# Moving four gate tiles from the rwkv_pre block into the doubling levels of rwkv_pairs, with the staging buffers, semaphores and arena layout that go with it

A Trainium2 kernel in raw Bass, reviewed for correctness before it was run.

## The reference

~~~python
import math, functools
import jax, jax.numpy as jnp
from jax import lax
import numpy as np
D_MODEL = 1024
BATCH = 1
SEQ = 256
DEPTH = 1
DEC_BATCH = 8
DEC_SEQ = 8
PAST_LEN = 2048
PAGE_SIZE = 128
N_META = 16
HEAD_DIM = 64
A_WIDTH = D_MODEL // 2
A_HEADS = A_WIDTH // HEAD_DIM
B_WIDTH = D_MODEL // 2
B_HEADS = B_WIDTH // HEAD_DIM
W_LORA = 64
A_LORA = 64
G_LORA = 128
A_PROJ = 3 * A_WIDTH + W_LORA + A_LORA + G_LORA
B_PROJ = 3 * B_WIDTH + B_HEADS
P_TOTAL = A_PROJ + B_PROJ + 2 * D_MODEL
N_GROUPS = 4
EXP_PER_GROUP = 8
N_EXPERTS = N_GROUPS * EXP_PER_GROUP
TOP_K_IN_GROUP = 2
EXPERT_FF = D_MODEL // 4
Q_BLOCK = 128
RMS_EPS = 1e-6
GN_EPS = 64e-5
NEG_INF = -1e30
kernel_name = 'rwkv7_fox_gated_hier_moe_step'
def rms_norm(x, w):
    xf = x.astype(jnp.float32)
    y = xf * lax.rsqrt(jnp.mean(xf * xf, axis=-1, keepdims=True) + RMS_EPS)
    return (y * w.astype(jnp.float32)).astype(x.dtype)
def rwkv_scan(s0, r, w, k, v, kk, a):
    tm = lambda u: jnp.moveaxis(u.astype(jnp.float32), 1, 0)
    xs = (tm(r), tm(w), tm(k), tm(v), tm(kk), tm(kk * a))
    def step(s, inp):
        r_t, w_t, k_t, v_t, kk_t, b_t = inp
        sa = jnp.einsum('bhvk,bhk->bhv', s, kk_t)
        s = s * w_t[:, :, None, :] - sa[..., None] * b_t[:, :, None, :] + v_t[..., None] * k_t[:, :, None, :]
        return s, jnp.einsum('bhvk,bhk->bhv', s, r_t)
    s_fin, o = lax.scan(step, s0.astype(jnp.float32), xs)
    return s_fin, jnp.moveaxis(o, 0, 1)
def rwkv_branch(za, shift0, s0, p):
    b, t, _ = za.shape
    za_prev = jnp.concatenate([shift0[:, None, :].astype(za.dtype), za[:, :-1]], axis=1)
    zs = za + (za_prev - za) * p['mu']
    i1, i2, i3 = A_WIDTH, 2 * A_WIDTH, 3 * A_WIDTH
    i4 = i3 + W_LORA
    i5 = i4 + A_LORA
    r, k, v = zs[..., :i1], zs[..., i1:i2], zs[..., i2:i3]
    wl, al, gl = zs[..., i3:i4], zs[..., i4:i5], zs[..., i5:]
    log_w = -math.exp(-0.5) * jax.nn.sigmoid((p['w0'] + jnp.tanh(wl) @ p['w2']).astype(jnp.float32))
    a = jax.nn.sigmoid((p['a0'] + al @ p['a2']).astype(jnp.float32))
    g = (jax.nn.sigmoid(gl) @ p['g2']).astype(jnp.float32)
    heads = lambda u: u.astype(jnp.float32).reshape(b, t, A_HEADS, HEAD_DIM)
    kk = heads(k * p['k_k'])
    kk = kk * lax.rsqrt(jnp.maximum(jnp.sum(kk * kk, axis=-1, keepdims=True), 1e-24))
    k_mod = k.astype(jnp.float32) * (1.0 + (a - 1.0) * p['k_a'].astype(jnp.float32))
    rh, kh, vh, ah, wh = heads(r), heads(k_mod), heads(v), heads(a), jnp.exp(heads(log_w))
    s_fin, o = rwkv_scan(s0, rh, wh, kh, vh, kk, ah)
    mean = jnp.mean(o, axis=-1, keepdims=True)
    var = jnp.mean(jnp.square(o - mean), axis=-1, keepdims=True)
    o = (o - mean) * lax.rsqrt(var + GN_EPS)
    o = o * p['lnx_w'].astype(jnp.float32).reshape(A_HEADS, HEAD_DIM) + p['lnx_b'].astype(jnp.float32).reshape(A_HEADS, HEAD_DIM)
    bonus = jnp.sum(rh * kh * p['r_k'].astype(jnp.float32), axis=-1, keepdims=True) * vh
    out = ((o + bonus).reshape(b, t, A_WIDTH) * g).astype(za.dtype)
    return out, s_fin, za[:, -1]
def fox_features(zb, f_bias, q_norm, k_norm):
    b, t, _ = zb.shape
    heads = lambda u: u.reshape(b, t, B_HEADS, HEAD_DIM)
    q = rms_norm(heads(zb[..., :B_WIDTH]), q_norm)
    k = rms_norm(heads(zb[..., B_WIDTH:2 * B_WIDTH]), k_norm)
    v = heads(zb[..., 2 * B_WIDTH:3 * B_WIDTH])
    log_f = jax.nn.log_sigmoid((zb[..., 3 * B_WIDTH:] + f_bias).astype(jnp.float32))
    return q, k, v, log_f
def fox_attend(q, c_q, pos_q, k, v, c_k, pos_k):
    s = jnp.einsum('bqhd,bkhd->bhqk', q.astype(jnp.float32), k.astype(jnp.float32)) * (HEAD_DIM ** -0.5)
    s = s + jnp.swapaxes(c_q, 1, 2)[:, :, :, None] - jnp.swapaxes(c_k, 1, 2)[:, :, None, :]
    s = jnp.where(pos_k[None, :] <= pos_q[:, None], s, NEG_INF)
    pr = jax.nn.softmax(s, axis=-1)
    return jnp.einsum('bhqk,bkhd->bqhd', pr, v.astype(jnp.float32))
def fox_prompt(q, k, v, log_f):
    b, L = q.shape[0], q.shape[1]
    c = jnp.cumsum(log_f, axis=1)
    pos = jnp.arange(L)
    o_meta = fox_attend(q[:, :N_META], c[:, :N_META], pos[:N_META],
                        k[:, :N_META], v[:, :N_META], c[:, :N_META], pos[:N_META])
    n_blk = (L - N_META) // Q_BLOCK
    def one_block(i):
        start = N_META + i * Q_BLOCK
        qb = lax.dynamic_slice_in_dim(q, start, Q_BLOCK, axis=1)
        cb = lax.dynamic_slice_in_dim(c, start, Q_BLOCK, axis=1)
        return fox_attend(qb, cb, start + jnp.arange(Q_BLOCK), k, v, c, pos)
    o_blk = lax.map(one_block, jnp.arange(n_blk))
    o_real = jnp.moveaxis(o_blk, 0, 1).reshape(b, n_blk * Q_BLOCK, B_HEADS, HEAD_DIM)
    return jnp.concatenate([o_meta, o_real], axis=1)
def fox_sample(q, k, v, log_f, k_past, v_past, lf_past):
    past, t = k_past.shape[1], q.shape[1]
    lf_past = lf_past.astype(jnp.float32)
    r_past = lax.cumsum(lf_past, axis=1, reverse=True) - lf_past
    c_new = jnp.cumsum(log_f, axis=1)
    keys = jnp.concatenate([k_past, k.astype(k_past.dtype)], axis=1)
    vals = jnp.concatenate([v_past, v.astype(v_past.dtype)], axis=1)
    c_k = jnp.concatenate([-r_past, c_new], axis=1)
    return fox_attend(q, c_new, past + jnp.arange(t), keys, vals, c_k, jnp.arange(past + t))
def token_mixer(h, shift0, s0, attend, p):
    xn = rms_norm(h, p['ln1'])
    z = xn @ p['w_in']
    c1 = A_PROJ
    c2 = c1 + B_PROJ
    c3 = c2 + D_MODEL
    za, zb, ga, gb = z[..., :c1], z[..., c1:c2], z[..., c2:c3], z[..., c3:]
    oa, s_new, shift_new = rwkv_branch(za, shift0, s0, p)
    q, k, v, log_f = fox_features(zb, p['f_bias'], p['q_norm'], p['k_norm'])
    ob = attend(q, k, v, log_f)
    b, t, _ = h.shape
    ob = ob.reshape(b, t, B_WIDTH).astype(h.dtype)
    merged = jax.nn.sigmoid(ga) * (oa @ p['proj_a']) + jax.nn.sigmoid(gb) * (ob @ p['proj_b'])
    return (merged @ p['w_out']).astype(h.dtype), (k, v, log_f, s_new, shift_new)
def hier_moe(x, router_grp, router_exp, w1, w3, w2):
    shp = x.shape
    xt = x.reshape(-1, D_MODEL)
    n_tok = xt.shape[0]
    grp_prob = jax.nn.softmax((xt @ router_grp).astype(jnp.float32), axis=-1)
    gp, gi = lax.top_k(grp_prob, 1)
    exp_logits = (xt @ router_exp).astype(jnp.float32).reshape(n_tok, N_GROUPS, EXP_PER_GROUP)
    sel = jnp.take_along_axis(exp_logits, gi[:, :, None], axis=1)[:, 0]
    ev, ei = lax.top_k(sel, TOP_K_IN_GROUP)
    ew = jax.nn.softmax(ev, axis=-1) * gp
    eid = gi * EXP_PER_GROUP + ei
    combine = jnp.sum(jax.nn.one_hot(eid, N_EXPERTS, dtype=jnp.float32) * ew[..., None], axis=1)
    y = jnp.zeros((n_tok, D_MODEL), jnp.float32)
    for e in range(N_EXPERTS):
        hid = jax.nn.silu(xt @ w1[e]) * (xt @ w3[e])
        y = y + combine[:, e:e + 1] * (hid @ w2[e]).astype(jnp.float32)
    return y.astype(x.dtype).reshape(shp)
def setup_inputs(seed: int = 0) -> dict:
    key = jax.random.key(seed)
    keys = list(jax.random.split(key, 48))
    f32 = jnp.float32
    def nrm(shape, scale):
        return jax.random.normal(keys.pop(), shape, f32) * scale
    def gain(shape):
        return 1.0 + nrm(shape, 0.02)
    n_pages = PAST_LEN // PAGE_SIZE
    n_used = DEC_BATCH * n_pages
    n_phys = n_used + max(1, n_used // 4)
    f_center = jnp.linspace(1.0, 4.0, B_HEADS).astype(f32)
    inp = {}
    inp['x_prompt'] = nrm((BATCH, SEQ, D_MODEL), 1.0)
    inp['x_sample'] = nrm((DEC_BATCH, DEC_SEQ, D_MODEL), 1.0)
    inp['cache_k'] = nrm((DEPTH, n_phys, PAGE_SIZE, B_HEADS, HEAD_DIM), 1.0)
    inp['cache_v'] = nrm((DEPTH, n_phys, PAGE_SIZE, B_HEADS, HEAD_DIM), 1.0)
    inp['cache_logf'] = jax.nn.log_sigmoid(f_center + nrm((DEPTH, n_phys, PAGE_SIZE, B_HEADS), 1.0))
    inp['state_rwkv'] = nrm((DEPTH, DEC_BATCH, A_HEADS, HEAD_DIM, HEAD_DIM), 0.3)
    inp['state_shift'] = nrm((DEPTH, DEC_BATCH, A_PROJ), 1.0)
    inp['page_table'] = jax.random.permutation(keys.pop(), n_phys)[:n_used].reshape(DEC_BATCH, n_pages).astype(jnp.int32)
    inp['meta_tokens'] = nrm((N_META, D_MODEL), 1.0)
    inp['ln1_w'] = gain((DEPTH, D_MODEL))
    inp['w_in'] = nrm((DEPTH, D_MODEL, P_TOTAL), D_MODEL ** -0.5)
    inp['rwkv_mu'] = jax.random.uniform(keys.pop(), (DEPTH, A_PROJ), f32)
    inp['rwkv_w0'] = nrm((DEPTH, A_WIDTH), 0.5)
    inp['rwkv_w2'] = nrm((DEPTH, W_LORA, A_WIDTH), 0.5 * W_LORA ** -0.5)
    inp['rwkv_a0'] = nrm((DEPTH, A_WIDTH), 0.1)
    inp['rwkv_a2'] = nrm((DEPTH, A_LORA, A_WIDTH), 0.5 * A_LORA ** -0.5)
    inp['rwkv_g2'] = nrm((DEPTH, G_LORA, A_WIDTH), G_LORA ** -0.5)
    inp['rwkv_k_k'] = 0.85 + nrm((DEPTH, A_WIDTH), 0.05)
    inp['rwkv_k_a'] = 1.0 + nrm((DEPTH, A_WIDTH), 0.05)
    inp['rwkv_r_k'] = nrm((DEPTH, A_HEADS, HEAD_DIM), 0.1)
    inp['rwkv_lnx_w'] = gain((DEPTH, A_WIDTH))
    inp['rwkv_lnx_b'] = nrm((DEPTH, A_WIDTH), 0.02)
    inp['fox_q_norm'] = gain((DEPTH, HEAD_DIM))
    inp['fox_k_norm'] = gain((DEPTH, HEAD_DIM))
    inp['fox_f_bias'] = f_center + nrm((DEPTH, B_HEADS), 0.05)
    inp['proj_a'] = nrm((DEPTH, A_WIDTH, D_MODEL), A_WIDTH ** -0.5)
    inp['proj_b'] = nrm((DEPTH, B_WIDTH, D_MODEL), B_WIDTH ** -0.5)
    inp['w_out'] = nrm((DEPTH, D_MODEL, D_MODEL), D_MODEL ** -0.5)
    inp['ln2_w'] = gain((DEPTH, D_MODEL))
    inp['router_grp'] = nrm((DEPTH, D_MODEL, N_GROUPS), D_MODEL ** -0.5)
    inp['router_exp'] = nrm((DEPTH, D_MODEL, N_EXPERTS), D_MODEL ** -0.5)
    inp['exp_w1'] = nrm((DEPTH, N_EXPERTS, D_MODEL, EXPERT_FF), D_MODEL ** -0.5)
    inp['exp_w3'] = nrm((DEPTH, N_EXPERTS, D_MODEL, EXPERT_FF), D_MODEL ** -0.5)
    inp['exp_w2'] = nrm((DEPTH, N_EXPERTS, EXPERT_FF, D_MODEL), EXPERT_FF ** -0.5)
    inp['ln_f'] = gain((D_MODEL,))
    return inp
def reference(x_prompt, x_sample, cache_k, cache_v, cache_logf, state_rwkv, state_shift, page_table,
              meta_tokens, ln1_w, w_in, rwkv_mu, rwkv_w0, rwkv_w2, rwkv_a0, rwkv_a2, rwkv_g2,
              rwkv_k_k, rwkv_k_a, rwkv_r_k, rwkv_lnx_w, rwkv_lnx_b, fox_q_norm, fox_k_norm, fox_f_bias,
              proj_a, proj_b, w_out, ln2_w, router_grp, router_exp, exp_w1, exp_w3, exp_w2, ln_f):
    b_p = x_prompt.shape[0]
    b_s = x_sample.shape[0]
    n_pages = page_table.shape[1]
    past = n_pages * PAGE_SIZE
    meta = jnp.broadcast_to(meta_tokens[None].astype(x_prompt.dtype), (b_p, N_META, D_MODEL))
    hp = jnp.concatenate([meta, x_prompt], axis=1)
    hs = x_sample
    out_p = ([], [], [], [], [])
    out_s = ([], [], [], [], [])
    for l in range(DEPTH):
        p = {'ln1': ln1_w[l], 'w_in': w_in[l], 'mu': rwkv_mu[l], 'w0': rwkv_w0[l], 'w2': rwkv_w2[l],
             'a0': rwkv_a0[l], 'a2': rwkv_a2[l], 'g2': rwkv_g2[l], 'k_k': rwkv_k_k[l], 'k_a': rwkv_k_a[l],
             'r_k': rwkv_r_k[l], 'lnx_w': rwkv_lnx_w[l], 'lnx_b': rwkv_lnx_b[l], 'q_norm': fox_q_norm[l],
             'k_norm': fox_k_norm[l], 'f_bias': fox_f_bias[l], 'proj_a': proj_a[l], 'proj_b': proj_b[l],
             'w_out': w_out[l]}
        shift0 = jnp.zeros((b_p, A_PROJ), hp.dtype)
        s0 = jnp.zeros((b_p, A_HEADS, HEAD_DIM, HEAD_DIM), jnp.float32)
        mix_p, st_p = token_mixer(hp, shift0, s0, fox_prompt, p)
        hp = hp + mix_p
        k_past = cache_k[l][page_table].reshape(b_s, past, B_HEADS, HEAD_DIM)
        v_past = cache_v[l][page_table].reshape(b_s, past, B_HEADS, HEAD_DIM)
        lf_past = cache_logf[l][page_table].reshape(b_s, past, B_HEADS)
        attend_s = functools.partial(fox_sample, k_past=k_past, v_past=v_past, lf_past=lf_past)
        mix_s, st_s = token_mixer(hs, state_shift[l], state_rwkv[l], attend_s, p)
        hs = hs + mix_s
        for lst, arr in zip(out_p, st_p):
            lst.append(arr)
        for lst, arr in zip(out_s, st_s):
            lst.append(arr)
        if l == DEPTH - 1:
            hp = hp[:, N_META:]
        hp = hp + hier_moe(rms_norm(hp, ln2_w[l]), router_grp[l], router_exp[l], exp_w1[l], exp_w3[l], exp_w2[l])
        hs = hs + hier_moe(rms_norm(hs, ln2_w[l]), router_grp[l], router_exp[l], exp_w1[l], exp_w3[l], exp_w2[l])
    y_prompt = rms_norm(hp, ln_f)
    y_sample = rms_norm(hs, ln_f)
    k_p, v_p, lf_p, rw_p, sh_p = (jnp.stack(a, axis=0) for a in out_p)
    k_s, v_s, lf_s, rw_s, sh_s = (jnp.stack(a, axis=0) for a in out_s)
    return (y_prompt, y_sample, k_p, v_p, lf_p, rw_p, sh_p, k_s, v_s, lf_s, rw_s, sh_s)
_drawn_inputs = setup_inputs
def setup_inputs(seed=0):
    import zlib
    import numpy as np
    out = dict(_drawn_inputs(seed))
    spreads = {}
    factors = {'rwkv_k_k': 17.218,
     'rwkv_lnx_w': 8.0,
     'rwkv_lnx_b': 16.571,
     'fox_q_norm': 33.203,
     'ln_f': 7.503,
     'ln2_w': 4.8}
    for name, (base, spread) in spreads.items():
        noise = np.random.default_rng([zlib.crc32(name.encode()), seed]).standard_normal(out[name].shape)
        drawn = base * np.exp(spread * noise) if base else spread * noise
        out[name] = __import__('jax').numpy.asarray(drawn.astype(out[name].dtype))
    for name, factor in factors.items():
        out[name] = (out[name] * factor).astype(out[name].dtype)
    return out
~~~

## The kernel before

This version passed the check below.

Parts that the change does not touch are left out, as marked.

~~~python
import math
import concourse.bass as bass
from concourse import mybir
from contextlib import ExitStack
DM, SEQ, NMETA, HD = 1024, 256, 16, 64
DB, DS = 8, 8
PAGE, NPAGES = 128, 16
AW = BW = DM // 2
NH = AW // HD
NPAIR = NH // 2
LORA, GL = 64, 128
AP_ = 3 * AW + 2 * LORA + GL
NG, EPG, FF = 4, 8, 256
NE = NG * EPG
LP = NMETA + SEQ
NS = DB * DS
T = LP + NS
P = 128
KT = DM // P
ROWS = [P, P, T - 2 * P]
NT = len(ROWS)
ATILES = AP_ // P
ZC = 1 + LP + DB * (1 + DS)
TW = NT * P
CH = 32
LAST = LP % CH
NCH = LP // CH + 1
DECAY = math.exp(-0.5)
RMS_EPS, GN_EPS, NEG = 1e-6, 64e-5, -1e30
SLOTS, SLOT = 8, 2048
CAP = 32
QE = P // CAP
NQD = NE // QE
MAXOV = 2 * (T - NMETA) // (CAP + 1)
MU, W0, A0, KK, KA, RK, LNW, LNB = (0, ATILES, ATILES + 4, ATILES + 8, ATILES + 12, ATILES + 16,
                                    ATILES + 20, ATILES + 24)
NPRM = ATILES + 28
# ... lines 38 to 47 left out
class Space:
    def __init__(self, tensor, lo, hi):
        self.t, self.at, self.hi = tensor, lo, hi
    def __call__(self, *shape, parts=P):
        n = math.prod(shape)
        assert self.at + n <= self.hi, (self.at, n, self.hi)
        v = self.t[0:parts, self.at:self.at + n]
        self.at += n
# ... lines 56 to 63 left out
def build(nc, A, O):
    f32, i32 = mybir.dt.float32, mybir.dt.int32
    ALU, ACT, AX = mybir.AluOpType, mybir.ActivationFunctionType, mybir.AxisListType
# ... lines 67 to 69 left out
    def S(name):
        if name not in sems:
            sems[name] = nc.alloc_semaphore(name=name)
# ... lines 73 to 77 left out
    with ctx:
        NF = 53000
        arena = ctx.enter_context(nc.sbuf_tensor("arena", [P, NF], f32))
        pt_row = ctx.enter_context(nc.sbuf_tensor("pt_row", [1, DB * NPAGES], i32))
        pt_col = ctx.enter_context(nc.sbuf_tensor("pt_col", [P, 1], i32))
        bank = [ctx.enter_context(nc.psum_tensor(f"bank{i}", [P, 512], f32)) for i in range(8)]
# ... lines 84 to 127 left out
        cn_tm = sp1(NH)
        cn8 = sp1(DB, NH, parts=DS)
        shift_out = sp1(AP_, parts=1 + DB)
        lft = sp1(4, NT, NH)
        junk = xn
        ss, ms, rt, rstd = (small[:, i * NT:(i + 1) * NT] for i in range(4))
        s16 = [sp1(NT, 2 * NH) for _ in range(4)]
        sq = xt
        spf = Space(arena, mark_xn, mark_xn + NT * DM)
        fp, fpT = spf(2, 3, P), spf(2, 3, P)
        fm, fmT = spf(LP), spf(NT, P)
        qm = spf(NPAIR, 2 * NMETA)
        selm = spf(P, parts=NH)
        rep16 = spf(P, parts=NMETA)
        fnm, fsum, frs = (spf(2, 2) for _ in range(3))
        mnm, msum, mrs = (spf(1) for _ in range(3))
        UNITS = [(g, e) for g in range(NPAIR) for e in range(2)]
        NU = len(UNITS)
        vcol = lambda h: slice(2 * BW + h * HD, 2 * BW + (h + 1) * HD)
        PW = [P, P, NMETA]
        f_st, f_si = (sp1(NT, P) for _ in range(2))
        cmg = sp1(P // DS)
        A_vs = O["v_s"].rearrange("(b t) n -> b t n", t=DS)
        def page_numbers(sp, s, b):
            return [sp.value_load(pt_row[0:1, bass.ds(b * NPAGES + 4 * (s % 4) + n, 1)], min_val=0,
                                  max_val=A["ck"].shape[0] - 1) for n in range(4)]
        def load_pages(sp, s, pages):
            src = A["ck"] if s < 4 else A["cv"]
            for n in range(4):
                sp.dma_start(slot[s][:, n * BW:(n + 1) * BW],
                             src[bass.ds(pages[n], 1)].rearrange("a p n -> (a p) n")).then_inc(full[s], 16)
        gates_dram = nc.dram_tensor("gates_dram", (2 * (DM // P), P, T), f32, kind="Internal").ap()
        NGT = 2 * (DM // P)
        GT_PRE, GT_PAIRS = 10, 12
        stage = [arena[:, NF - (2 - i) * T:NF - (1 - i) * T] for i in range(2)]
        def merge_load(n):
            return A["w_proj"][n] if n < 4 else A["w_out"][n - 4]
        def gate_mm(pe, j, b, ks):
            n, a = divmod(j, 2)
            if a == 0 and ks[0] == 0:
                pe.wait_ge(full[n], first_fill[n])
            w = slot[n].rearrange("p (k a n) -> p k a n", k=KT, a=2)
            for k in ks:
                mm = nc.tensor.matmul(bank[b][:, 0:T], w[:, k, a, :], xnT[:, k, :], start=(k == 0), stop=(k == KT - 1))
            return mm
        def expert_load(sp, q, part, j):
            s = QE * part + j
            sp.dma_start(wslot[s], A["w_exp"][QE * q + j, part]).then_inc(full[s], 16)
        zslots = [(0, 1), (2, 3), (4, 5)]
        aslots = [6, 7, 0, 1, 2, 3, 4]
        first_fill = [16 * (2 + (s in aslots)) if s < 6 else 32 for s in range(SLOTS)]
        with nc.Block("proj") as block:
            @block.sync
            def _(sp):
                sp.dma_start(xt[0:NMETA, 0, :], A["meta"]).then_inc(S("x_in0"), 16)
                sp.dma_start(xt[NMETA:P, 0, :], A["xp"][0:P - NMETA, :]).then_inc(S("x_in0"), 16)
                sp.dma_start(xt[:, 1, :], A["xp"][P - NMETA:2 * P - NMETA, :]).then_inc(S("x_in1"), 16)
                sp.dma_start(xt[0:NMETA, 2, :], A["xp"][2 * P - NMETA:SEQ, :]).then_inc(S("x_in2"), 16)
                sp.dma_start(xt[NMETA:ROWS[2], 2, :], A["xs"]).then_inc(S("x_in2"), 16)
                sp.dma_start(lnb, ln_row[0, :].partition_broadcast(P)).then_inc(S("ln_in"), 16)
                for c, pair in enumerate(zslots):
                    for half, s in enumerate(pair):
                        sp.dma_start(slot[s], A["w_zb"][c, half]).then_inc(full[s], 16)
                for c, s in enumerate(aslots):
                    if s < 6:
                        sp.wait_ge(S("zb_ps"), 3 * (s // 2) + 3)
                    sp.dma_start(slot[s], A["w_za"][c]).then_inc(full[s], 16)
# ... lines 195 to 500 left out
            def _(dve):
# ... lines 502 to 572 left out
                for u in range(NU):
# ... lines 574 to 579 left out
                    dve.sem_inc(S("fnm_ready"), 1)
                    if u and u % 2 == 0:
                        dve.wait_ge(S("fo_ps"), u)
                        nc.vector.tensor_copy(obT[:, u // 2 - 1, 0:2 * P], bank[6 + (u // 2 - 1) % 2][:, 0:2 * P])\
# ... lines 584 to 619 left out
        DIFF = {12: 0, 13: 1, 4: 2, 5: 3, 6: 4, 7: 5, 0: 6, 1: 7, 2: 8, 3: 9, 8: 10, 9: 11, 10: 12, 11: 13}
# ... lines 621 to 629 left out
        AL, BE, KA_, RH, VV = range(5)
# ... lines 631 to 636 left out
        with nc.Block("rwkv_pre") as block:
            @block.sync
            def _(sp):
                sp.dma_start(lora, A["lora"]).then_inc(S("lora_in"), 16)
                for j in range(GT_PRE):
                    sp.wait_ge(S("gt_sb"), j + 1)
                    sp.dma_start(gates_dram[j], stage[j % 2]).then_inc(S(f"gt_out{j % 2}"), 16)
                    if j % 2:
                        s = j // 2
                        load_pages(sp, s, page_numbers(sp, s, 0))
                for i in range(2):
                    sp.wait_ge(S(f"gt_out{i}"), 16 * (GT_PRE // 2))
            @block.gpsimd
            def _(pool):
# ... lines 651 to 668 left out
            def _(pe):
                def gate_tile(j):
                    if j >= 2:
                        pe.wait_ge(S("gt_sb"), j - 1)
                    gate_mm(pe, j, 6 + j % 2, range(KT)).then_inc(S("gt_ps"), 1)
                gate_tile(0)
                pe.wait_ge(S("lora_in"), 16)
# ... lines 676 to 706 left out
                for g in range(NPAIR):
                    if g >= 2:
                        pe.wait_ge(S("kk_done"), g - 1)
                    nc.tensor.matmul(bank[(5, 0, 1, 2)[g]][:, 0:T], headones, pex[:, g, :], start=True, stop=True)\
                        .then_inc(S("bon_ps"), 1)
                for j in range(5, GT_PRE):
                    gate_tile(j)
            @block.scalar
            def _(act):
                def gate_out(j):
                    act.wait_ge(S("gt_ps"), j + 1)
                    if j >= 2:
                        act.wait_ge(S(f"gt_out{j % 2}"), 16 * (j // 2))
                    nc.scalar.activation(stage[j % 2], bank[6 + j % 2][:, 0:T], ACT.Copy).then_inc(S("gt_sb"), 1)
                act.wait_ge(S("z12_ready"), 2)
                nc.scalar.activation(thw[0:LORA, :], z12[0:LORA, :], ACT.Tanh).then_inc(S("th_ready"), 1)
                nc.scalar.activation(sgl, z13, ACT.Sigmoid).then_inc(S("sgl_ready"), 1)
                gate_out(0)
                for g in range(NPAIR):
                    act.wait_ge(S("w_ps"), g + 1)
# ... lines 727 to 738 left out
                mm.then_inc(S("kkr_ready"), 1)
                gate_out(1)
                for g in range(NPAIR):
                    act.wait_ge(S("g_ps"), g + 1)
                    nc.scalar.activation(gate[:, g, :], bank[2 + g][:, 0:T], ACT.Copy).then_inc(S("gate_sb"), 1)
                act.wait_ge(S("kn_ready"), 1)
                nc.scalar.activation(kn8, kn8, ACT.Sqrt).then_inc(S("kn_rt"), 1)
                gate_out(2)
                gate_out(3)
                act.wait_ge(S("cs_ready"), 1)
                act.wait_ge(S("rkk_ready"), 1)
                nc.scalar.activation(pin, cs, ACT.Exp, scale=DECAY).then_inc(S("pin_ready"), 1)
                gate_out(4)
                act.wait_ge(S("bon_ps"), 4)
                nc.scalar.activation(pex, sg, ACT.Exp, scale=-DECAY).then_inc(S("pex_ready"), 1)
                nc.scalar.activation(cs, cs, ACT.Exp, scale=-DECAY).then_inc(S("p_ready"), 1)
                for j in range(5, GT_PRE):
                    gate_out(j)
            @block.vector
            def _(dve):
# ... lines 759 to 813 left out
                    ch(nc.vector.tensor_tensor(bonus[:, g, :], bank[(5, 0, 1, 2)[g]][:, 0:T], ar[:, VV, g, 0:T], mult))
                dve.wait_ge(S("pin_ready"), 1)
                ch(nc.vector.tensor_tensor(arT(BE), av, pin, mult))
                ch(nc.vector.tensor_tensor(arT(KA_), kraw, pin, mult))
                dve.wait_ge(S("pex_ready"), 1)
                ch(nc.vector.tensor_tensor(arT(AL), kkr, pex, mult))
                dve.wait_ge(S("p_ready"), 1)
                ch(nc.vector.tensor_tensor(arT(RH), arT(RH), cs, mult))
                ch(nc.vector.tensor_copy(pend[:, :, 0:NCH - 1], cs[:, :, CH - 1:LP:CH]))
                ch(nc.vector.tensor_copy(pend[:, :, NCH - 1:NCH], cs[:, :, LP - 1:LP]))
                ch(nc.vector.tensor_copy(pend[:, :, NCH:], cs[:, :, LP + DS - 1:T:DS]))
        retire()
        assert low.at == base
        stin = low(NPAIR, 4, P)
        sout = stin
        s0c = low(NPAIR, DB, HD)
        sbd = low(NPAIR, HD)
        sp4 = Space(arena, mark3, NF)
        al_tm = sp4(NPAIR, NT, P)
        wt = al_tm
        v_tm, be_tm, ke_tm = (sp4(NPAIR, NT, P) for _ in range(3))
        mark_qb = sp4.at
        qb = sp4(NPAIR, 2, NT, 3, CH)
        mark_nn = sp4.at
        nn = sp4(NPAIR, 2, NT, CH)
        cd = sp4(NPAIR, 2, 2, NT, CH)
        mark_bv = sp4.at
        bvn = sp4(NPAIR, NT, P)
        scaled = Space(arena, mark_bv, sp4.at)(2, 2, TW)
        sv = Space(arena, mark_bv, sp4.at)
        us_a = sv(4, P)
        vmm = sv(2, 4, P)
        um = sp4(NPAIR, NT, P)
        xl = sp4(NPAIR, P)
        fin = Space(arena, mark_qb, mark_nn)
        soutp = fin(2, P)
        us = [us_a, fin(4, P)]
        snew = [Space(arena, mark_nn, mark_nn + DB * HD)(DB, HD), fin(DB, HD)]
        hs = [slice(h * HD, (h + 1) * HD) for h in range(2)]
        strips = [slice(CH * i, CH * i + CH) for i in range(4)]
        def tok(j, i):
            return slice(j * P + CH * i, j * P + CH * i + CH)
        def chunk(c):
            return c // 4, (strips[c % 4] if c < NCH - 1 else slice(0, LAST)), slice(CH * c, min(CH * c + CH, LP))
        SLOTS_OF = ((0, 2, 0), (0, 4, 2), (2, 4, 6))
        assert LP - 2 * P == LAST and NCH == 9
        with nc.Block("rwkv_pairs") as block:
            @block.sync
            def _(sp):
                for g in range(NPAIR):
                    for b in range(DB):
                        sp.dma_start(stin[hs[b % 2], g, b // 2, :].rearrange("p (h k) -> p h k", h=2),
                                     A["state"][b, 2 * g:2 * g + 2].rearrange("h v k -> v h k"))\
                            .then_inc(S(f"w_state{g}"), 16)
                for g in range(NPAIR):
                    sp.wait_ge(S("w_so_sb"), g + 1)
                    for b in range(DB):
                        sp.dma_start(O["rw_s"][b, 2 * g:2 * g + 2].rearrange("h v k -> v h k"),
                                     sout[hs[b % 2], g, b // 2, :].rearrange("p (h k) -> p h k", h=2))\
                            .then_inc(S("w_out"), 16)
                for n, j in enumerate(range(GT_PRE, GT_PAIRS)):
                    sp.wait_ge(S("w_gt_sb"), n + 1)
                    sp.dma_start(gates_dram[j], stage[1]).then_inc(S("w_gt_out"), 16)
                load_pages(sp, GT_PRE // 2, page_numbers(sp, GT_PRE // 2, 0))
                sp.wait_ge(S("w_gt_out"), 16 * (GT_PAIRS - GT_PRE))
                sp.wait_ge(S("w_sp_sb"), 1)
                for g in range(NPAIR):
                    sp.dma_start(O["rw_p"][2 * g:2 * g + 2].rearrange("h v k -> v h k"),
                                 soutp[hs[g % 2], g // 2, :].rearrange("p (h k) -> p h k", h=2)).then_inc(S("w_out"), 16)
                sp.wait_ge(S("w_out"), 16 * (NPAIR * DB + NPAIR))
            @block.gpsimd
            def _(pool):
                ch = Chain(pool, S("w_pool"))
                ch(nc.gpsimd.memset(scaled, 0.0))
                ch(nc.gpsimd.memset(sbd, 0.0))
                for g in range(NPAIR):
                    if g >= 2:
                        pool.wait_ge(S("w_bkT"), g - 1)
                    for n, src in enumerate((BE, KA_)):
                        for lo, hi, w, p0, p1 in ((0, LP - LAST, CH, 0, NCH - 1), (LP - LAST, LP, LAST, NCH - 1, NCH),
                                                  (LP, T, DS, NCH, NCH + DB)):
                            v = lambda a: a[:, lo:hi].rearrange("p (c t) -> p c t", t=w)
                            ch(nc.gpsimd.tensor_tensor(v(scaled[:, g % 2, n, :]), v(ar[:, src, g, :]),
                                                       bc(pend[:, g, p0:p1], 2, w), mult))
                    pool.sem_inc(S("w_bk"), 1)
                for g in range(NPAIR):
                    pool.wait_ge(S("w_x_sb"), g + 1)
                    ch(nc.gpsimd.tensor_copy(xl[0:LAST, g, :], um[0:LAST, g, 2, :]))
                pool.sem_inc(S("w_xl"), 1)
                for g in range(NPAIR):
                    if g >= 2:
                        pool.wait_ge(S("w_sn_ps"), g - 1)
                    ch(nc.gpsimd.tensor_tensor(vmm[:, g % 2], bc(v_tm[:, g, 2, :], 1, 4), bc(cm4, 2, P), mult))
                    pool.sem_inc(S("w_vmm"), 1)
            @block.tensor
            def _(pe):
                mm_ = nc.tensor.matmul
                def turn(b, src, name):
# ... lines 912 to 943 left out
                N_ = lambda g: lambda h, j, i: nn[strips[i], g, h, j, :]
                Q_ = lambda g, lo, hi: lambda h, j, i: qb[strips[i], g, h, j, lo:hi, :].rearrange("p a c -> p (a c)")
                x_at = lambda b, at: lambda h, j, i: bank[b][strips[i], at + (h * NT + j) * CH:at + (h * NT + j + 1) * CH]
                y_at = lambda b, w: lambda h, j, i: bank[b][strips[i], (h * NT + j) * 2 * CH:(h * NT + j) * 2 * CH + w * CH]
                tm_at = lambda b: lambda h, j, i: bank[b][strips[i], j * P + h * HD:j * P + h * HD + HD]
                tm = lambda m, g: lambda h, j, i: m[strips[i], g, j, hs[h]]
                def level(g, n):
                    bx, by = 2 * g, 2 * g + 1
                    if n == 1:
                        pe.wait_ge(S("w_mk"), g + 1)
                        if g == 0:
                            pe.wait_ge(S("w_al_sb"), NPAIR)
                            pe.wait_ge(S("w_v_sb"), NPAIR)
                        if g == 1:
                            pe.wait_ge(S("w_mk"), NPAIR - 1)
                        if g == 2:
                            pe.wait_ge(S("w_mk"), NPAIR)
                        if g == 3:
                            pe.wait_ge(S("w_bk_sb"), 2 * NPAIR)
                        blocks(x_at(bx, 0), N_(g), Q_(g, 1, 2)).then_inc(S("w_lx"), 1)
                        blocks(tm_at(by), Q_(g, 2, 3), tm(v_tm, g)).then_inc(S("w_bv"), 1)
                        return
                    if n < 5:
                        pe.wait_ge(S("w_q_sb"), NPAIR * (n - 2) + g + 1)
                    else:
                        pe.wait_ge(S("w_t_sb"), NPAIR * (n - 2) + g + 1)
                    if n == 2:
                        pe.wait_ge(S("w_bv_sb"), g + 1)
                    w = 2 if n < 5 else 1
                    blocks(y_at(by, w), N_(g), Q_(g, 0, w)).then_inc(S("w_ly"), 1)
                for g in range(NPAIR):
                    prepare(g)
                for n in range(1, 6):
                    for g in range(NPAIR):
                        level(g, n)
                for g in range(NPAIR):
                    pe.wait_ge(S(f"w_state{g}"), 16 * DB)
                    for q in range(4):
                        mm = nc.tensor.transpose(bank[2 * g][:, q * P:(q + 1) * P], stin[:, g, q, :], ident)
                    mm.then_inc(S("w_s0T"), 1)
                pe.wait_ge(S("w_s0_sb"), 2)
                for g in range(NPAIR):
                    pe.wait_ge(S("w_t_sb"), 4 * NPAIR + max(g, 1) + 1)
                    for j in range(NT):
                        for h in range(2):
                            for i in range(4):
                                mm = mm_(bank[i][hs[h], g * 96 + j * CH:g * 96 + (j + 1) * CH], al_tm[strips[i], g, j, hs[h]],
                                         qb[strips[i], g, h, j, 0, :], start=True, stop=True)
                mm.then_inc(S("w_wt"), 1)
                pe.wait_ge(S("w_s0_sb"), NPAIR)
                for g in range(NPAIR):
                    blocks(tm_at(4 + g), Q_(g, 0, 1), tm(bvn, g)).then_inc(S("w_x"), 1)
                def sample_u(g):
                    if g == 0:
                        pe.wait_ge(S("w_wt_sb"), 4)
                        pe.wait_ge(S("w_x_sb"), NPAIR)
                    for i in range(3):
                        for h in range(2):
                            mm = mm_(bank[h][strips[i], 0:4 * HD], wt[hs[h], g, 2, strips[i]],
                                     s0c[hs[h], g, 2 * i:2 * i + 4, :].rearrange("p b v -> p (b v)"), start=True, stop=True)
                    mm.then_inc(S("w_su"), 1)
                def sample_old(g):
                    if g:
                        pe.wait_ge(S("w_os_sb"), g)
                    for b in range(DB):
                        for h in range(2):
                            mm = mm_(bank[5][hs[h], b * DS:(b + 1) * DS], s0c[hs[h], g, b, :],
                                     ar[hs[h], RH, g, LP + b * DS:LP + (b + 1) * DS], start=True, stop=True)
                    mm.then_inc(S("w_os"), 1)
                def sample_state(g):
# ... lines 1014 to 1016 left out
                    for src, val, first in ((ke_tm, vmm[:, g % 2], True), (be_tm, us[g % 2], False)):
                        for h in range(2):
                            for i, (lo, hi, _) in enumerate(SLOTS_OF):
                                mm = mm_(bank[2 + i][hs[h], 0:(hi - lo) * HD].rearrange("p (s v) -> p s v", v=HD),
                                         src[strips[i], g, 2, hs[h]], val[strips[i], lo:hi, hs[h]], start=first, stop=not first)
                    mm.then_inc(S("w_sn_ps"), 1)
                def sample_out(g):
# ... lines 1024 to 1037 left out
                    if g < NPAIR - 1:
                        sample_old(g + 1)
                    if g:
                        sample_out(g - 1)
                sample_out(NPAIR - 1)
                pe.wait_ge(S("w_os_sb"), NPAIR)
                pe.wait_ge(S("w_so_sb"), NPAIR)
                for c in range(NCH):
                    j, r, cols = chunk(c)
                    if c:
                        pe.wait_ge(S("w_s"), c)
                    for g in range(NPAIR):
                        for h in range(2):
                            mm = mm_(bank[1 + h][r, g * HD:(g + 1) * HD], wt[hs[h], g, j, r], sbd[hs[h], g, :],
                                     start=True, stop=True)
                    mm.then_inc(S("w_u"), 1)
                    for g in range(NPAIR):
                        for h in range(2):
                            mm = mm_(bank[4 + g][hs[h], P + cols.start:P + cols.stop], sbd[hs[h], g, :],
                                     ar[hs[h], RH, g, cols], start=True, stop=True)
                    mm.then_inc(S("w_or"), 1)
                    for src, val, first in ((ke_tm, v_tm, True), (be_tm, um, False)):
                        if not first:
                            pe.wait_ge(S("w_um"), c + 1)
                        for g in range(NPAIR):
                            for h in range(2):
                                mm = mm_(bank[0][hs[h], g * HD:(g + 1) * HD], src[r, g, j, hs[h]],
                                         val[r, g, j, hs[h]], start=first and g == 0,
                                         stop=not first and g == NPAIR - 1)
                    mm.then_inc(S("w_sp"), 1)
                    if c < 8:
                        n, q = divmod(c, 4)
                        if n and q == 0:
                            pe.wait_ge(S("w_gt_sb"), n)
                        mm = gate_mm(pe, GT_PRE + n, 3, range(2 * q, 2 * q + 2))
                        if q == 3:
                            mm.then_inc(S("w_gt"), 1)
                pe.wait_ge(S("w_s"), NCH)
                pe.wait_ge(S("w_gt_sb"), GT_PAIRS - GT_PRE)
                for g in range(NPAIR):
                    for j in range(NT):
                        for h in range(2):
                            for i in range(4):
                                mm_(bank[i][hs[h], g * 96 + j * CH:g * 96 + (j + 1) * CH], v_tm[strips[i], g, j, hs[h]],
                                    cd[strips[i], g, h, 1, j, :], start=True, stop=False)
                            for i in range(4):
                                mm = mm_(bank[i][hs[h], g * 96 + j * CH:g * 96 + (j + 1) * CH], um[strips[i], g, j, hs[h]],
                                         cd[strips[i], g, h, 0, j, :], start=False, stop=True)
                mm.then_inc(S("w_o"), 1)
                pe.wait_ge(S("w_o1_sb"), 1)
                for q in range(2):
                    mm = nc.tensor.transpose(bank[4][:, q * P:(q + 1) * P],
                                             sbd[:, 2 * q:2 * q + 2, :].rearrange("p g v -> p (g v)"), ident)
                mm.then_inc(S("w_sp_ps"), 1)
            @block.scalar
            def _(act):
                cp = lambda out, in_, **k: nc.scalar.activation(out, in_, ACT.Copy, **k)
                b3 = lambda b: bank[b][:, 0:NT * P].rearrange("p (j t) -> p j t", j=NT)
                for g in range(NPAIR):
                    act.wait_ge(S("w_alT"), g + 1)
                    cp(al_tm[:, g], b3(0), scale=-1.0).then_inc(S("w_al_sb"), 1)
                    act.wait_ge(S("w_vT"), g + 1)
                    cp(v_tm[:, g], b3(1)).then_inc(S("w_v_sb"), 1)
                    act.wait_ge(S("w_beT"), g + 1)
                    cp(be_tm[:, g], b3(6)).then_inc(S("w_bk_sb"), 1)
                    act.wait_ge(S("w_bkT"), g + 1)
                    cp(ke_tm[:, g], b3(7)).then_inc(S("w_bk_sb"), 1)
                qv = lambda g: qb[:, g].rearrange("p h j a c -> p (h j) a c")[:, :, 1, :]
                for g in range(NPAIR):
                    act.wait_ge(S("w_t_sb"), g + 1)
                    cp(qv(g), bank[2 * g][:, 0:192].rearrange("p (a c) -> p a c", c=CH)).then_inc(S("w_q_sb"), 1)
                    act.wait_ge(S("w_bv"), g + 1)
                    if g == 0:
                        act.wait_ge(S("w_bkT"), NPAIR)
                    cp(bvn[:, g], b3(2 * g + 1)).then_inc(S("w_bv_sb"), 1)
                for n in (2, 3):
                    for g in range(NPAIR):
                        act.wait_ge(S("w_t_sb"), NPAIR * (n - 1) + g + 1)
                        cp(qv(g), bank[2 * g + 1][:, 0:384].rearrange("p (a s c) -> p a s c", s=2, c=CH)[:, :, 1, :])\
                            .then_inc(S("w_q_sb"), 1)
                for g in range(NPAIR):
                    act.wait_ge(S("w_s0T"), g + 1)
                    cp(s0c[:, g].rearrange("p b v -> p (b v)"), bank[2 * g][:, :]).then_inc(S("w_s0_sb"), 1)
                wv = wt.rearrange("p g j (i c) -> p (g j) i c", i=4)
                act.wait_ge(S("w_wt"), 1)
                for i in (2, 3):
                    cp(wv[:, :, i, :], bank[i][:, 0:384].rearrange("p (a c) -> p a c", c=CH)).then_inc(S("w_wt_sb"), 1)
                for g in range(NPAIR):
                    act.wait_ge(S("w_x"), g + 1)
                    cp(um[:, g], b3(4 + g)).then_inc(S("w_x_sb"), 1)
                for g in range(NPAIR + 1):
                    if g < NPAIR:
                        act.wait_ge(S("w_os"), g + 1)
                        cp(ar[:, AL, g, LP:T], bank[5][:, 0:NS]).then_inc(S("w_os_sb"), 1)
                    if g:
                        act.wait_ge(S("w_so"), g)
                        cp(sout[:, g - 1].rearrange("p q t -> p (q t)"), bank[6][:, :]).then_inc(S("w_so_sb"), 1)
                for n in range(GT_PAIRS - GT_PRE):
                    act.wait_ge(S("w_gt"), n + 1)
                    if n:
                        act.wait_ge(S("w_gt_out"), 16 * n)
                    cp(stage[1], bank[3][:, 0:T]).then_inc(S("w_gt_sb"), 1)
                act.wait_ge(S("w_or"), NCH)
                for g in range(NPAIR):
                    cp(ar[:, AL, g, 0:LP], bank[4 + g][:, P:P + LP]).then_inc(S("w_o1_sb"), 1)
                act.wait_ge(S("w_sp_ps"), 1)
                cp(soutp.rearrange("p q t -> p (q t)"), bank[4][:, 0:2 * P]).then_inc(S("w_sp_sb"), 1)
            @block.vector
            def _(dve):
                ch = Chain(dve, S("w_dve"))
                TT, STT = nc.vector.tensor_tensor, nc.vector.scalar_tensor_tensor
                for g in range(NPAIR):
                    dve.wait_ge(S("w_pr"), g + 1)
                    for h in range(2):
                        b = bank[2 + 2 * (g % 2) + h]
                        v = b[:, 0:384].rearrange("p (s j w c) -> p w j s c", s=2, j=NT, w=2)
                        ch(TT(qb[:, g, h, :, 1:3, :], v[:, 0], bc(n_st, 2, 2), mult))
                        ch(TT(cd[:, g, h].rearrange("p s j c -> p j s c"), v[:, 1], bc(m_si, 2, 2), mult))
                    q = qb[:, g].rearrange("p h j a c -> p (h j) a c")
                    nv = nn[:, g].rearrange("p h j c -> p (h j) c")
                    ch(nc.vector.transpose(nv, q[:, :, 1, :]))
                    ch(TT(q[:, :, 0, :], q[:, :, 1, :], bc(ident32, 1, 2 * NT), add))
                    dve.sem_inc(S("w_mk"), 1)
                for n in range(1, 6):
                    for g in range(NPAIR):
                        q = qb[:, g].rearrange("p h j a c -> p (h j) a c")
                        nv = nn[:, g].rearrange("p h j c -> p (h j) c")
                        if n == 1:
                            dve.wait_ge(S("w_lx"), g + 1)
                            nc.vector.transpose(nv, bank[2 * g][:, 0:192].rearrange("p (a c) -> p a c", c=CH))\
                                .then_inc(S("w_t_sb"), 1)
                            continue
                        dve.wait_ge(S("w_ly"), NPAIR * (n - 2) + g + 1)
                        y = bank[2 * g + 1][:, 0:384].rearrange("p (a s c) -> p a s c", s=2, c=CH)
                        if n < 5:
# ... lines 1173 to 1181 left out
                def add_old(g):
                    dve.wait_ge(S("w_sn_ps"), g + 1)
                    for i, (lo, hi, b) in enumerate(SLOTS_OF):
                        v = snew[g % 2][:, b:b + hi - lo, :]
                        ch(TT(v, v, bank[2 + i][:, 0:(hi - lo) * HD].rearrange("p (s v) -> p s v", v=HD), add))
                    dve.sem_inc(S("w_snew"), 1)
                for g in range(NPAIR):
# ... lines 1189 to 1204 left out
                for c in range(NCH):
                    j, r, cols = chunk(c)
                    dve.wait_ge(S("w_u"), c + 1)
                    x = um[r, :, j, :] if c < NCH - 1 else xl[r]
                    for h in range(2):
                        mm = TT(um[r, :, j, hs[h]], bank[1 + h][r, 0:NPAIR * HD].rearrange("p (g v) -> p g v", g=NPAIR),
# ... lines 1211 to 1253 left out
        NPOST = NGT - GT_PAIRS
        with nc.Block("rwkv_post") as block:
            @block.sync
            def _(sp):
                for n in range(NPOST):
                    j = GT_PAIRS + n
                    sp.wait_ge(S("p_gt_sb"), n + 1)
                    sp.dma_start(gates_dram[j], stage[j % 2]).then_inc(S(f"p_gt_out{j % 2}"), 16)
                    if j % 2:
                        load_pages(sp, j // 2, page_numbers(sp, j // 2, 0))
                for i in range(2):
                    sp.wait_ge(S(f"p_gt_out{i}"), 16 * (NPOST // 2))
# ... lines 1266 to 1287 left out
            def _(pe):
# ... lines 1289 to 1291 left out
                def gate_tile(j):
                    n = j - GT_PAIRS
                    if n >= 2:
                        pe.wait_ge(S("p_gt_sb"), n - 1)
                    gate_mm(pe, j, 6 + j % 2, range(KT)).then_inc(S("p_gt"), 1)
                gate_tile(GT_PAIRS)
                for g in range(NPAIR):
                    pe.wait_ge(S("osq_ready"), g + 1)
                    mm = nc.tensor.matmul(bank[4][strip(g), 0:T], head_cols, osq[:, g, :], start=True, stop=True)
                mm.then_inc(S("ov_ps"), 1)
                gate_tile(GT_PAIRS + 1)
                pe.wait_ge(S("ov_rc"), 1)
                for g in range(NPAIR):
                    nc.tensor.matmul(bank[g][:, 0:T], half_bc[strip(g), :], ovs[strip(g), :], start=True, stop=True)\
                        .then_inc(S("ob_ps"), 1)
                for j in range(GT_PAIRS + 2, NGT):
                    gate_tile(j)
            @block.scalar
            def _(act):
                def gate_out(j):
                    n = j - GT_PAIRS
                    act.wait_ge(S("p_gt"), n + 1)
                    if n >= 2:
                        act.wait_ge(S(f"p_gt_out{j % 2}"), 16 * (n // 2))
                    nc.scalar.activation(stage[j % 2], bank[6 + j % 2][:, 0:T], ACT.Copy).then_inc(S("p_gt_sb"), 1)
                for g in range(NPAIR):
                    act.wait_ge(S("oc_ready"), g + 1)
                    nc.scalar.activation(osq[:, g, :], oo[:, g, :], ACT.Square).then_inc(S("osq_ready"), 1)
                gate_out(GT_PAIRS)
                act.wait_ge(S("ov_ready"), 1)
                nc.scalar.activation(ovs, ovs, ACT.Sqrt).then_inc(S("ort_ready"), 1)
                for j in range(GT_PAIRS + 1, NGT):
                    gate_out(j)
            @block.vector
            def _(dve):
# ... lines 1327 to 1355 left out
        gates_in = nc.alloc_semaphore(name="gates_in")
        with nc.Block("cache") as block:
            @block.sync
            def _(sp):
# ... lines 1360 to 1366 left out
                sp.wait_ge(S("sco_ps"), DB - 1)
                sp.dma_start(gsb, gates_dram.rearrange("j p t -> p j t")).then_inc(gates_in, 16)
                for n in range(4):
                    sp.wait_ge(S("kT_done"), 4 * (DB - 1) + n + 1)
# ... lines 1371 to 1516 left out
            def _(dve):
                ch = Chain(dve, S("cache_dve"))
                def turn_keys(b, m):
                    dve.wait_ge(full[m], kneed(b, m))
                    if b >= 2 and m == 0:
                        dve.wait_ge(S("sco_ps"), b - 1)
                    nc.vector.transpose(kT[b % 2][:, :, 128 * m:128 * m + 128].rearrange("p j (n k) -> p n j k", n=4),
# ... lines 1524 to 1590 left out
        ND = DM // P
# ... lines 1592 to 1683 left out
        np_i = ctx.enter_context(nc.sbuf_tensor("np_i", [1, 1], i32))
        gop_i = ctx.enter_context(nc.sbuf_tensor("gop_i", [1, MAXOV], i32))
        with nc.Block("route") as block:
# ... lines 1687 to 1724 left out
            def _(pe):
# ... lines 1726 to 1736 left out
                E_ = NG + NE
# ... lines 1738 to 1753 left out
            def _(dve):
                ch = Chain(dve, S("route_dve"))
                TT, TS, STT, TR = (nc.vector.tensor_tensor, nc.vector.tensor_scalar, nc.vector.scalar_tensor_tensor,
# ... lines 1757 to 1857 left out
        OVQ = 3
        used = ("w13a_used", "w13b_used")
        ybank = (0, 1, 2, 3, 6, 7)
        with nc.Block("moe") as block:
# ... lines 1862 to 1877 left out
            def _(pe):
# ... lines 1879 to 1918 left out
                def outputs(q):
# ... lines 1920 to 1928 left out
                    for half in range(2):
                        for f in range(2):
                            for j in range(QE):
                                s = 2 * QE + j
                                if half == 0 and f == 0:
                                    pe.wait_ge(full[s], efills[s] + 16 * (q + 1))
                                mm = nc.tensor.matmul(bank[4 + half][j * CAP:(j + 1) * CAP, :],
# ... lines 1936 to 2145 left out
def kernel(**inputs):
# ... lines 2147 to 2189 left out
    for n, a in arrays.items():
        a = _np.ascontiguousarray(a)
        maps["in_" + n] = a
        A[n] = nc.dram_tensor("in_" + n, a.shape, _mybir.dt.from_np(a.dtype), kind="ExternalInput").ap()
    for n, s in outs.items():
        O[n] = nc.dram_tensor("out_" + n, s, _mybir.dt.float32, kind="ExternalOutput").ap()
    A["cn_dram"] = nc.dram_tensor("cn_dram", (NS, NH), _mybir.dt.float32, kind="Internal").ap()
# ... lines 2197 to 2206 left out
~~~

## The change

The change computes gate tiles 6 to 9 during levels 2 to 5 of the block inverse in `rwkv_pairs`, where TensorE otherwise waits on ScalarE and VectorE. Two contraction steps of a tile follow each pair's level. The tiles accumulate in banks 0 and 2, which are idle after level 1, and leave through both `stage` buffers with one DMA semaphore per buffer. To free room for `stage[0]`, `xl` moves from the end of `sp4` into the `fin` space laid over `qb`.

~~~diff
--- before.py
+++ after.py
@@ -157,9 +157,9 @@
                 sp.dma_start(slot[s][:, n * BW:(n + 1) * BW],
                              src[bass.ds(pages[n], 1)].rearrange("a p n -> (a p) n")).then_inc(full[s], 16)
         gates_dram = nc.dram_tensor("gates_dram", (2 * (DM // P), P, T), f32, kind="Internal").ap()
         NGT = 2 * (DM // P)
-        GT_PRE, GT_PAIRS = 10, 12
+        GT_PRE, GT_LEVELS, GT_PAIRS = 6, 10, 12
         stage = [arena[:, NF - (2 - i) * T:NF - (1 - i) * T] for i in range(2)]
         def merge_load(n):
             return A["w_proj"][n] if n < 4 else A["w_out"][n - 4]
         def gate_mm(pe, j, b, ks):
@@ -843,12 +843,12 @@
         sv = Space(arena, mark_bv, sp4.at)
         us_a = sv(4, P)
         vmm = sv(2, 4, P)
         um = sp4(NPAIR, NT, P)
-        xl = sp4(NPAIR, P)
         fin = Space(arena, mark_qb, mark_nn)
         soutp = fin(2, P)
         us = [us_a, fin(4, P)]
+        xl = fin(NPAIR, P)
         snew = [Space(arena, mark_nn, mark_nn + DB * HD)(DB, HD), fin(DB, HD)]
         hs = [slice(h * HD, (h + 1) * HD) for h in range(2)]
         strips = [slice(CH * i, CH * i + CH) for i in range(4)]
         def tok(j, i):
@@ -864,19 +864,24 @@
                     for b in range(DB):
                         sp.dma_start(stin[hs[b % 2], g, b // 2, :].rearrange("p (h k) -> p h k", h=2),
                                      A["state"][b, 2 * g:2 * g + 2].rearrange("h v k -> v h k"))\
                             .then_inc(S(f"w_state{g}"), 16)
+                def gates_out(lo, hi):
+                    for j in range(lo, hi):
+                        sp.wait_ge(S("w_gt_sb"), j - GT_PRE + 1)
+                        sp.dma_start(gates_dram[j], stage[j % 2]).then_inc(S(f"w_gt_out{j % 2}"), 16)
+                        if j % 2:
+                            load_pages(sp, j // 2, page_numbers(sp, j // 2, 0))
+                gates_out(GT_PRE, GT_LEVELS)
                 for g in range(NPAIR):
                     sp.wait_ge(S("w_so_sb"), g + 1)
                     for b in range(DB):
                         sp.dma_start(O["rw_s"][b, 2 * g:2 * g + 2].rearrange("h v k -> v h k"),
                                      sout[hs[b % 2], g, b // 2, :].rearrange("p (h k) -> p h k", h=2))\
                             .then_inc(S("w_out"), 16)
-                for n, j in enumerate(range(GT_PRE, GT_PAIRS)):
-                    sp.wait_ge(S("w_gt_sb"), n + 1)
-                    sp.dma_start(gates_dram[j], stage[1]).then_inc(S("w_gt_out"), 16)
-                load_pages(sp, GT_PRE // 2, page_numbers(sp, GT_PRE // 2, 0))
-                sp.wait_ge(S("w_gt_out"), 16 * (GT_PAIRS - GT_PRE))
+                gates_out(GT_LEVELS, GT_PAIRS)
+                for i in range(2):
+                    sp.wait_ge(S(f"w_gt_out{i}"), 8 * (GT_PAIRS - GT_PRE))
                 sp.wait_ge(S("w_sp_sb"), 1)
                 for g in range(NPAIR):
                     sp.dma_start(O["rw_p"][2 * g:2 * g + 2].rearrange("h v k -> v h k"),
                                  soutp[hs[g % 2], g // 2, :].rearrange("p (h k) -> p h k", h=2)).then_inc(S("w_out"), 16)
@@ -975,8 +980,16 @@
                     prepare(g)
                 for n in range(1, 6):
                     for g in range(NPAIR):
                         level(g, n)
+                        if n >= 2:
+                            t = n - 2
+                            if t >= 2 and g == 0:
+                                pe.wait_ge(S("w_gt_sb"), t - 1)
+                            mm = gate_mm(pe, GT_PRE + t, 2 * (t % 2), range(2 * g, 2 * g + 2))
+                    if n >= 2:
+                        mm.then_inc(S("w_gt"), 1)
+                pe.wait_ge(S("w_gt_sb"), GT_LEVELS - GT_PRE)
                 for g in range(NPAIR):
                     pe.wait_ge(S(f"w_state{g}"), 16 * DB)
                     for q in range(4):
                         mm = nc.tensor.transpose(bank[2 * g][:, q * P:(q + 1) * P], stin[:, g, q, :], ident)
@@ -1067,10 +1080,10 @@
                     mm.then_inc(S("w_sp"), 1)
                     if c < 8:
                         n, q = divmod(c, 4)
                         if n and q == 0:
-                            pe.wait_ge(S("w_gt_sb"), n)
-                        mm = gate_mm(pe, GT_PRE + n, 3, range(2 * q, 2 * q + 2))
+                            pe.wait_ge(S("w_gt_sb"), GT_LEVELS - GT_PRE + n)
+                        mm = gate_mm(pe, GT_LEVELS + n, 3, range(2 * q, 2 * q + 2))
                         if q == 3:
                             mm.then_inc(S("w_gt"), 1)
                 pe.wait_ge(S("w_s"), NCH)
                 pe.wait_ge(S("w_gt_sb"), GT_PAIRS - GT_PRE)
@@ -1109,13 +1122,22 @@
                     act.wait_ge(S("w_bv"), g + 1)
                     if g == 0:
                         act.wait_ge(S("w_bkT"), NPAIR)
                     cp(bvn[:, g], b3(2 * g + 1)).then_inc(S("w_bv_sb"), 1)
+                def gate_out(j, b):
+                    n = j - GT_PRE
+                    act.wait_ge(S("w_gt"), n + 1)
+                    if n >= 2:
+                        act.wait_ge(S(f"w_gt_out{j % 2}"), 16 * (n // 2))
+                    cp(stage[j % 2], bank[b][:, 0:T]).then_inc(S("w_gt_sb"), 1)
                 for n in (2, 3):
                     for g in range(NPAIR):
                         act.wait_ge(S("w_t_sb"), NPAIR * (n - 1) + g + 1)
                         cp(qv(g), bank[2 * g + 1][:, 0:384].rearrange("p (a s c) -> p a s c", s=2, c=CH)[:, :, 1, :])\
                             .then_inc(S("w_q_sb"), 1)
+                    gate_out(GT_PRE + n - 2, 2 * (n % 2))
+                gate_out(GT_PRE + 2, 0)
+                gate_out(GT_PRE + 3, 2)
                 for g in range(NPAIR):
                     act.wait_ge(S("w_s0T"), g + 1)
                     cp(s0c[:, g].rearrange("p b v -> p (b v)"), bank[2 * g][:, :]).then_inc(S("w_s0_sb"), 1)
                 wv = wt.rearrange("p g j (i c) -> p (g j) i c", i=4)
@@ -1131,13 +1153,10 @@
                         cp(ar[:, AL, g, LP:T], bank[5][:, 0:NS]).then_inc(S("w_os_sb"), 1)
                     if g:
                         act.wait_ge(S("w_so"), g)
                         cp(sout[:, g - 1].rearrange("p q t -> p (q t)"), bank[6][:, :]).then_inc(S("w_so_sb"), 1)
-                for n in range(GT_PAIRS - GT_PRE):
-                    act.wait_ge(S("w_gt"), n + 1)
-                    if n:
-                        act.wait_ge(S("w_gt_out"), 16 * n)
-                    cp(stage[1], bank[3][:, 0:T]).then_inc(S("w_gt_sb"), 1)
+                for j in range(GT_LEVELS, GT_PAIRS):
+                    gate_out(j, 3)
                 act.wait_ge(S("w_or"), NCH)
                 for g in range(NPAIR):
                     cp(ar[:, AL, g, 0:LP], bank[4 + g][:, P:P + LP]).then_inc(S("w_o1_sb"), 1)
                 act.wait_ge(S("w_sp_ps"), 1)
~~~

## The check

The check is the build for the chip, then a run in the instruction-level simulator with its race detector on. The run must end, and the outputs must be finite and agree with the reference within bounds. The ways it can end:

A. it passes
B. a data race: two accesses to the same memory (SBUF, PSUM or DRAM) that nothing orders, a PSUM bank conflict among them
C. a semaphore race: a wait that different increments can meet, or an increment or clear that is not ordered with a wait and can change what the wait sees
D. deadlock or hang: instructions wait on each other for ever, whether the build finds the cycle, the simulator stops, or the run times out
E. NaN or inf turns up in an output or on the way
F. wrong values: finite, but they differ from the reference by more than the check allows
G. a read of memory that was never written or still holds another tile's data, or an access out of bounds
H. the build refuses the kernel: no space, an operand or instruction that the hardware rules do not allow, or a check of the builder such as low-precision accumulation
I. the chip stops the program with an error

## The review, before the run

**Gate counts (safe).** `rwkv_pre` now handles tiles 0–5. Each `gt_out{i}` receives 3 × 16 = 48, which equals `16 * (GT_PRE // 2)`. In `rwkv_pairs`, `w_gt` and `w_gt_sb` both reach 6: four from the levels and two from the chunk loop. Each `w_gt_out{i}` receives 48, matching `8 * (GT_PAIRS - GT_PRE)`. The stage reuse waits are 16 before tiles 8 and 9 and 32 before tiles 10 and 11. A buffer's next DMA cannot be issued before that wait has passed, so no other increment can meet it.

**Banks 0 and 2 (safe).**
- The first gate matmul into bank 0 follows `level(0, 2)`, which waits for `w_q_sb` ≥ 1. ScalarE's read of bank 0 is then finished. That read itself waited for VectorE's transpose through `w_t_sb`.
- Bank 2 is first used at n = 3, after `w_q_sb` ≥ 5, which covers the copy for pair 1.
- Reuse at n = 4 and n = 5 waits for `w_gt_sb` ≥ 1 and ≥ 2.
- The state transposes wait for `w_gt_sb` ≥ 4.
- Levels 2 to 5 write only the odd banks, so no other `start` falls inside an open gate group.

**Deadlock (none found).** `gate_out(6)` comes after all the n = 2 copies that level 3 needs. `gate_out(7)` comes after the n = 3 copies that level 4 needs. Level 5 needs only VectorE's `w_t_sb`. SP issues the DMAs of tiles 6–9 before it blocks on `w_so_sb`.

**Slots (safe).** Pages enter slots 3, 4 and 5 only after tiles 7, 9 and 11 have left PSUM, so the gate weights are no longer needed. The number of `full` increments per slot is unchanged.

**Stage space (safe).** The old `sp4` ended below `stage[1]`, at most at NF − 336. Without the 512 columns of `xl` it ends by NF − 848, below `stage[0]` at NF − 672.

**`fin` over `qb` (least trusted).** The sizes fit: 256 + 512 + 512 + 512 = 1792 of 2304. Lifetimes are the issue. Relative to `mark_qb`, `xl` occupies [768, 1280), and `xl[:, 0, :]` occupies [768, 896). Pair g of `qb` starts at 576·g, with element offset 288·h + 96·j + 32·a + c. Pair 1, a = 0 is therefore at:
- h = 0, j = 2: [768, 800)
- h = 1, j = 0: [864, 896)

Both ranges lie inside `xl[:, 0, :]`. Strip 0 holds partitions 0–31, and the copy writes partitions 0–15.

GpSimd writes with `pool.wait_ge(S("w_x_sb"), g + 1)` followed by `tensor_copy(xl[0:LAST, g, :], ...)`. For g = 0 this needs only that ScalarE has evacuated bank 4 after `w_x` ≥ 1. TensorE meanwhile runs `blocks(tm_at(4 + g), Q_(g, 0, 1), tm(bvn, g))` for g = 1. No shown wait separates it from g = 0, and it reads exactly those `qb` columns.

Nothing makes GpSimd wait for `w_x` ≥ 2, and TensorE does not wait for GpSimd in that loop. The write and the read are unordered. The old separate `xl` made the per-pair wait sufficient. The aliased one also needs pair 1's product finished, for instance by `w_x_sb` ≥ NPAIR before the first copy.

The later copies are ordered. `xl[1]` and `xl[2]` fall in pair 1 after `w_x_sb` ≥ 2, and `xl[3]` falls in pair 2 after `w_x_sb` ≥ 4. The conflict is a single copy against two block positions.

`snew[1]` also moves, to [1280, 1792) over pairs 2 and 3. Its first VectorE writer is not shown. If it follows `w_su`, as the sample path suggests, it comes after every `qb` read in TensorE order.

The conflict could also corrupt pair 1's `um`, but a race detector should stop the run first.

Chances: A 7%, B 84%, C 2%, D 2%, E 0%, F 3%, G 1%, H 1%, I 0%.

Forecast: B

## The result

The version failed with a data race.

~~~text
RaceCondition: Single-core race (core 0)
WRITE(arena) without proper synchronization with prior op READ(arena) which is PE instruction #1463, but this WRITE is only synchronized with PE instructions through #1458.
Prior Instruction I-3087 :  PE Matmult out=[dt.float32@bank5_set+64:[[512, 32], [1, 64]]] in=[dt.float32@arena_set+49328:[[53000, 32], [1, 64]], dt.float32@arena_set+45136:[[53000, 32], [1, 32]]] start_tensor_calc=True stop_tensor_calc=True tile_size=(32, 32) tile_position=(0, 0) 
Current Instruction I-2012 :  PL TensorCopy wait:S[w_x_sb]>=1 out=[dt.float32@arena_set+45040:[[53000, 16], [1, 128]]] in=[dt.float32@arena_set+50672:[[53000, 16], [1, 128]]]  update:S[w_pool]++1
~~~

## The repair

A later version passed the same check. Against the failing version:

~~~diff
--- before.py
+++ after.py
@@ -895,20 +895,20 @@
                     if g >= 2:
                         pool.wait_ge(S("w_bkT"), g - 1)
                     for n, src in enumerate((BE, KA_)):
                         for lo, hi, w, p0, p1 in ((0, LP - LAST, CH, 0, NCH - 1), (LP - LAST, LP, LAST, NCH - 1, NCH),
                                                   (LP, T, DS, NCH, NCH + DB)):
                             v = lambda a: a[:, lo:hi].rearrange("p (c t) -> p c t", t=w)
                             ch(nc.gpsimd.tensor_tensor(v(scaled[:, g % 2, n, :]), v(ar[:, src, g, :]),
                                                        bc(pend[:, g, p0:p1], 2, w), mult))
                     pool.sem_inc(S("w_bk"), 1)
-                for g in range(NPAIR):
-                    pool.wait_ge(S("w_x_sb"), g + 1)
+                pool.wait_ge(S("w_x_sb"), NPAIR)
+                for g in range(NPAIR):
                     ch(nc.gpsimd.tensor_copy(xl[0:LAST, g, :], um[0:LAST, g, 2, :]))
                 pool.sem_inc(S("w_xl"), 1)
                 for g in range(NPAIR):
                     if g >= 2:
                         pool.wait_ge(S("w_sn_ps"), g - 1)
                     ch(nc.gpsimd.tensor_tensor(vmm[:, g % 2], bc(v_tm[:, g, 2, :], 1, 4), bc(cm4, 2, P), mult))
                     pool.sem_inc(S("w_vmm"), 1)
             @block.tensor
             def _(pe):
~~~

## Why

**The fault.** The change deletes `xl = sp4(NPAIR, P)` and adds `xl = fin(NPAIR, P)`. `fin` is `Space(arena, mark_qb, mark_nn)`, so `xl` now lies over `qb`. GpSimd's fill of `xl` kept its old waits: `pool.wait_ge(S("w_x_sb"), g + 1)` before each `tensor_copy(xl[0:LAST, g, :], um[0:LAST, g, 2, :])`. With `xl` in columns of its own, each copy depended only on its own pair of `um`. Over `qb`, it must also come after the last read of the columns it overwrites.

**The arithmetic.** `fin` first gives `soutp` 256 columns and `us[1]` 512, so `xl` starts at `mark_qb` + 768. The message puts the write at 45040 with 128 columns. That is `xl[:, 0, :]`, so `mark_qb` is 44272.

The read is at 45136 with 32 columns, which is `mark_qb` + 864 = 576 + 288. In `qb` a pair takes 576 columns and a head 288, so this is pair 1, h = 1, j = 0, a = 0. It covers [45136, 45168), the last 32 columns of the write [45040, 45168). The write covers 16 partitions of the strip and the read 32.

The other addresses agree:
- The matmul's output is at bank 5 + 64. `tm_at(4 + g)` gives that for g = 1, j = 0, h = 1.
- From 44272, `qb`, `nn` and `cd` take 2304 + 768 + 1536 columns, which puts `bvn` at 48880. The other operand, 49328, is 48880 + 384 + 64, which is pair 1, j = 0, h = 1.
- `um` starts at 50416, and the copy's input 50672 is `um[:, 0, 2, :]`.

**The order of events.** TensorE runs `blocks(tm_at(4 + g), Q_(g, 0, 1), tm(bvn, g)).then_inc(S("w_x"), 1)` for g = 0 and then for g = 1, with no wait between. ScalarE waits for `w_x` ≥ 1, copies bank 4 to `um[:, 0]` and raises `w_x_sb` to 1. GpSimd, at `wait:S[w_x_sb]>=1`, may then write `xl[:, 0, :]`. That wait vouches for TensorE only through pair 0's product.

The message says this as ordered "through #1458", with the read at #1463. If #1458 ends pair 0 and the order is j, h, strip, the fifth matmul of pair 1 is j = 0, h = 1, strip 0. `blocks` is left out above, so that count is consistent but not proved. The operand addresses identify the read without it.

Pair 1, h = 0, j = 2 at `mark_qb` + 768 has the same conflict. The remaining `xl` copies are ordered: g = 1 and g = 2 overwrite pair 1 after `w_x_sb` ≥ 2, and g = 3 overwrites pair 2 after `w_x_sb` ≥ 4.

**The repair.** It replaces the per-pair wait by one `pool.wait_ge(S("w_x_sb"), NPAIR)` before the loop. The fourth increment of `w_x_sb` follows ScalarE's wait for `w_x` ≥ 4, and so follows every TensorE read of `qb` in that stage. This adds the missing order and leaves the race detector nothing to report, so it is a cure and not a silencing. The `for` line is the same loop after the wait. The copy, `sem_inc(S("w_xl"), 1)` and the `w_bkT` lines shown around it are context.

**Not settled.** The detector stopped at its first finding, so the failing run says nothing of later code. The repaired version passed with this one change, which clears the rest as far as this check goes: gate tiles, banks 0 and 2, `stage`, and the moved `snew[1]`. The message names the read as the prior operation in the simulator. No run shows which would come first on a chip, or what the values would have been.

## On a chip

Nothing in the code keeps GpSimd's write behind TensorE's read, so on a chip a late matmul could load `um` values in place of part of pair 1's inverse block and give wrong numbers without an error. The Trainium skill's architecture page says that the engines run in parallel and that unsynchronised access to the same memory is a real hazard. How often the write would win is not run.

## The review in hindsight

The review forecast B and named the exact conflict. The deciding step was to compute the columns of both tenants: `xl[:, 0, :]` at [768, 896) against pair 1 of `qb` at [768, 800) and [864, 896). It then asked what `w_x_sb` ≥ 1 vouches for: "No shown wait separates it from g = 0, and it reads exactly those `qb` columns."

The tool's addresses reproduce the second range, 864 past `mark_qb`. The remedy it offered, `w_x_sb` ≥ NPAIR before the first copy, is the repair that passed. Its judgement that the later three copies are ordered also holds by the same arithmetic. It left the moved `snew[1]` open because its first VectorE writer is not shown, and the repaired run reported nothing there.

## What to carry to other kernels

When a buffer moves from its own space onto one that is still being read, work out again every wait in front of its writers. A wait that was enough for the data being copied need not cover the readers of the old tenant. Compute the column ranges of both tenants per loop trip, because trip g of the new buffer can lie over a different index of the old one. Then ask how far along its program each old reader and writer must be when the wait passes.
